# A change to a kernel

A Trainium2 kernel in raw Bass. Each change is traced through the code before it is run; then its result is given, and at the end why.

## The inputs

From the reference program:

~~~python
D_MODEL = 1024
BATCH = 1
SEQ = 2048
DEPTH = 2
CHUNK = 64
N_A_LAYERS = DEPTH // 2
N_B_LAYERS = DEPTH - N_A_LAYERS
RET_HEADS = 4
RET_QK_DIM = D_MODEL // RET_HEADS
RET_V_DIM = 2 * RET_QK_DIM
RET_WIDTH = RET_HEADS * RET_V_DIM
SWA_HEADS = 16
SWA_KV_HEADS = 2
SWA_GROUP = SWA_HEADS // SWA_KV_HEADS
SWA_HEAD_DIM = 64
SWA_WIDTH = SWA_HEADS * SWA_HEAD_DIM
WINDOW = 128
WINDOW_CHUNKS = WINDOW // CHUNK
ROPE_THETA = 10000.0
EPS = 1e-6
NEG_INF = -1e30
kernel_name = "yoco_retention_swa_sink_hybrid"
_drawn_inputs = setup_inputs
def setup_inputs(seed: int = 0) -> dict:
    key = jax.random.key(seed)
    ks = jax.random.split(key, 12)
    f32 = jnp.float32
    x = jax.random.normal(ks[0], (BATCH, SEQ, D_MODEL), f32)
    ret_norm = 1.0 + 0.02 * jax.random.normal(ks[1], (N_A_LAYERS, D_MODEL), f32)
    ret_w_in = jax.random.normal(ks[2], (N_A_LAYERS, D_MODEL, 2 * D_MODEL + 2 * RET_WIDTH), f32) * D_MODEL ** -0.5
    ret_w_out = jax.random.normal(ks[3], (N_A_LAYERS, RET_WIDTH, D_MODEL), f32) * RET_WIDTH ** -0.5
    kv_norm = 1.0 + 0.02 * jax.random.normal(ks[4], (D_MODEL,), f32)
    w_kv = jax.random.normal(ks[5], (D_MODEL, 2 * SWA_KV_HEADS * SWA_HEAD_DIM), f32) * D_MODEL ** -0.5
    swa_norm = 1.0 + 0.02 * jax.random.normal(ks[6], (N_B_LAYERS, D_MODEL), f32)
    swa_w_in = jax.random.normal(ks[7], (N_B_LAYERS, D_MODEL, 2 * SWA_WIDTH), f32) * D_MODEL ** -0.5
    swa_sinks = 2.0 + jax.random.normal(ks[8], (N_B_LAYERS, SWA_HEADS), f32)
    swa_w_out = jax.random.normal(ks[9], (N_B_LAYERS, SWA_WIDTH, D_MODEL), f32) * SWA_WIDTH ** -0.5
    final_norm = 1.0 + 0.02 * jax.random.normal(ks[10], (D_MODEL,), f32)
    return {"x": x, "ret_norm": ret_norm, "ret_w_in": ret_w_in, "ret_w_out": ret_w_out,
            "kv_norm": kv_norm, "w_kv": w_kv, "swa_norm": swa_norm, "swa_w_in": swa_w_in,
            "swa_sinks": swa_sinks, "swa_w_out": swa_w_out, "final_norm": final_norm}
def setup_inputs(seed=0):
    import zlib
    import numpy as np
    out = dict(_drawn_inputs(seed))
    spreads = {}
    factors = {'kv_norm': 8.0, 'swa_norm': 8.0, 'swa_sinks': 8.0, 'final_norm': 2.923}
    for name, (base, spread) in spreads.items():
        noise = np.random.default_rng([zlib.crc32(name.encode()), seed]).standard_normal(out[name].shape)
        drawn = base * np.exp(spread * noise) if base else spread * noise
        out[name] = __import__('jax').numpy.asarray(drawn.astype(out[name].dtype))
    for name, factor in factors.items():
        out[name] = (out[name] * factor).astype(out[name].dtype)
    return out
~~~

## The kernel

This version passes the check below. Parts that the changes do not touch are left out, as marked.

~~~python
from contextlib import ExitStack
import numpy as np
import concourse.bass as bass
from concourse import mybir
F32 = mybir.dt.float32
F32R = mybir.dt.float32r
I32 = mybir.dt.int32
ALU = mybir.AluOpType
ACT = mybir.ActivationFunctionType
AX_X = mybir.AxisListType.X
P = 128
SEQ, D = 2048, 1024
BT = 512
BLOCKS = SEQ // BT
TT = BT // P
KT = D // P
HEADS, DK, DV = 4, 256, 512
RC = 256
SH, SKV, SD = 16, 2, 64
CH = 64
NCH = BT // CH
EPS = 1e-6
RSQRT_STEPS = 15
NEG = -1e30
# ... lines 25 to 31 stand in the diff
        self.unit, self.credit = unit, credit
        self.total = HEADS * head + post
class Place:
    def __init__(self, section, b=0, h=None):
        self.section, self.b, self.h = section, b, h
    def __call__(self, c, n):
# ... lines 38 to 40 left out
        if self.section == "post":
            base += HEADS * c.head
        assert base > 0
        value = self.b * (c.total * c.unit) + base * c.unit
# ... lines 45 to 51 stand in the diff
        def count(name, **kw):
            return Count(ctx.enter_context(nc.semaphore(name)), **kw)
        ps = ctx.enter_context(nc.psum_tensor("ps", [P, 8, 512], F32))
        raw = [sb(f"raw{i}", [P, CHUNK]) for i in range(2)]
        whi = [sb(f"whi{i}", [P, CHUNK], F32R) for i in range(2)]
        wlo = [sb(f"wlo{i}", [P, CHUNK], F32R) for i in range(2)]
        hres = sb("hres", [P, TT, D])
        xhi = sb("xhi", [P, KT, BT], F32R)
        xlo = sb("xlo", [P, KT, BT], F32R)
# ... lines 61 to 65 left out
        cosa = sb("cosa", [P, 2, BT])
# ... lines 67 to 69 left out
        gain = sb("gain", [P, 3, KT])
# ... lines 71 to 96 left out
        fr = sb("fr", [P, 12288], F32R)
        qhl = [fr[:, i * 1024:(i + 1) * 1024].rearrange("p (d t) -> p d t", d=2) for i in range(2)]
        khl = [fr[:, 2048 + i * 1024:2048 + (i + 1) * 1024].rearrange("p (d t) -> p d t", d=2) for i in range(2)]
        shl = [fr[:, 2048 + i * 1024:2048 + (i + 1) * 1024].rearrange("p (c k q) -> p c k q", c=2, k=2) for i in range(2)]
        kthl = [fr[:, 4096 + i * 1024:4096 + (i + 1) * 1024].rearrange("p (t d) -> p t d", t=TT) for i in range(2)]
# ... lines 102 to 109 stand in the diff
        sinp = ff[:, 1024:2048].rearrange("p (d t) -> p d t", d=2)
        on = ff[:, 0:2048].rearrange("p (t e) -> p t e", t=TT)
        sg = ff[:, 2048:4096].rearrange("p (t e) -> p t e", t=TT)
        krot = ff[:, 4096:5120].rearrange("p (d t) -> p d t", d=2)
        smask = ff[:, 5120:6144].rearrange("p (c k) -> p c k", c=2)
        qt = ff[:, 0:4096].rearrange("p (i n f c) -> p i n f c", i=2, n=NCH, f=4)
        sgt = ff[:, 4096:8192].rearrange("p (f t) -> p f t", f=KT)
        probs = ff[:, 8192:9216].rearrange("p (a j k) -> p a j k", a=2, j=4)
        rrow = ff[:, 8192:8704]
        rdiag = ff[:, 8704:9216].rearrange("p (t k) -> p t k", t=TT)
        qrot = ff[:, 9216:9728]
# ... lines 121 to 126 stand in the diff
        squares = ff[:, 0:4096].rearrange("p (t d) -> p t d", t=TT)
# ... lines 128 to 133 stand in the diff
        ropes_loaded = count("ropes_loaded", post=2, unit=16, credit=2)
# ... lines 135 to 139 left out
        sq_added = count("x_squares_added", post=7, credit=7)
# ... lines 141 to 147 left out
        x_hi = count("x_hi", post=16, credit=8)
        x_lo = count("x_lo", post=16, credit=8)
# ... lines 150 to 156 stand in the diff
        rrow_done = count("inverse_rms_row_stored", post=1)
# ... lines 158 to 174 left out
        a_new = count("state_new", head=2, credit=1)
        r_hi = count("r_hi", head=2)
        r_lo = count("r_lo", head=2)
# ... lines 178 to 195 left out
        kv_mm = count("kv_tile", post=3)
# ... lines 197 to 206 left out
        q2_parts = count("q_rope_products", post=16)
# ... lines 208 to 214 stand in the diff
        qk_masked = count("qk_masked", post=2)
# ... lines 216 to 223 left out
        p_tr = count("probabilities_transposed", post=16)
# ... lines 225 to 231 stand in the diff
        h2_add = count("h_added_window", post=8, credit=5)
# ... lines 233 to 235 left out
        INITS, CONSTS = 7, 5
        passed = ctx.enter_context(nc.semaphore("waits_passed"))
        block = ctx.enter_context(nc.Block())
        def chunk_view(c, kt):
            return [w[c % 2][:, :].rearrange("p (k n) -> p k n", k=kt) for w in (whi, wlo)]
        @block.sync
        def _(sp):
            for dst, src in ((idt[:, :], ident), (tri[:, :], mask), (rcol[:, :], ret_cols),
                             (gain[:, :, :], gains), (sink[:, :, :], sinks)):
                sp.dma_start(dst, src).then_inc(consts.sem, 16)
            def load_chunk(at, c, src, width=CHUNK):
                sp.wait_ge(w_split.sem, at(w_split, c - 1))
                sp.dma_start(raw[c % 2][:, 0:width], src).then_inc(w_loaded[c % 2].sem, 16)
            sp.wait_ge(inits.sem, INITS)
            with sp.Fori(0, BLOCKS) as b:
                with sp.Fori(0, HEADS) as h:
                    at = Place("head", b, h)
                    for c in range(HEAD_CHUNKS):
# ... lines 254 to 264 stand in the diff
            pool.memset(kwin[:, :, :, :], 0.0).then_inc(inits.sem, 1)
# ... lines 266 to 269 left out
            for n, c in enumerate(credited):
# ... lines 271 to 282 stand in the diff
            def x_root(at):
# ... lines 284 to 286 left out
            with pool.Fori(0, BLOCKS) as b:
                with pool.Fori(0, HEADS) as h:
                    at = Place("head", b, h)
                    for c in range(HEAD_CHUNKS):
                        split_chunk(at, c)
                        if c == 5:
                            pool.wait_ge(o_var.sem, at(o_var, 1))
# ... lines 294 to 300 stand in the diff
            def three(dst, lhs, rhs, start, stop):
                pe.matmul(dst, lhs[0], rhs[0], start=start, stop=False)
                pe.matmul(dst, lhs[0], rhs[1], start=False, stop=False)
                return pe.matmul(dst, lhs[1], rhs[0], start=False, stop=stop)
            def over_tokens(t, bank, c, width, xs, first_kt, kts, start, stop):
                w = chunk_view(c, kts)
                for k in range(kts):
# ... lines 308 to 319 stand in the diff
                pe.wait_ge(sq_added.sem, at(sq_added, 7))
                for t in range(TT):
                    mm = pe.matmul(ps[:, 0, t:t + 1], sqacc[:, t * P:(t + 1) * P], ones[:, 0:1], start=True, stop=True)
# ... lines 323 to 328 left out
            pe.wait_ge(consts.sem, 16 * CONSTS)
# ... lines 330 to 332 left out
            with pe.Fori(0, BLOCKS) as b:
                with pe.Fori(0, HEADS) as h:
# ... lines 335 to 426 left out
                    for n in range(2):
                        pe.wait_ge(w_split.sem, at(w_split, 7 + n))
                        w = chunk_view(6 + n, 4)
                        for t in range(TT):
# ... lines 431 to 434 left out
                            mm.then_inc(out_mm.sem if t < 3 else w_used.sem, 1)
# ... lines 436 to 439 left out
                for k in range(KT):
                    if k == 4:
                        pe.wait_ge(h_add.sem, at(h_add, 0))
# ... lines 443 to 465 stand in the diff
                        mm.then_inc(w_used.sem, 1)
                def transpose_q(i, t):
                    pe.wait_ge(q2_rot.sem, at(q2_rot, 2 * (4 * i + t + 1)))
                    for f in range(4):
                        tr = pe.transpose(ps[:, (4 if i == 0 else 0) + t, f * P:(f + 1) * P],
                                          qrot[:, f * P:(f + 1) * P], idt[:, :])
                    tr.then_inc(q2_tr.sem, 1)
                pe.wait_ge(w_split.sem, at(w_split, Q0 + 1))
# ... lines 474 to 484 left out
                pe.wait_ge(w_split.sem, at(w_split, Q0 + 2))
# ... lines 486 to 488 left out
                query_tile(0, 1, 2)
# ... lines 490 to 507 stand in the diff
                    i, n = divmod(s, NCH)
                    if n == 0:
# ... lines 510 to 517 stand in the diff
                                       qt[:, i, n, 2 * r:2 * r + 2, :].rearrange("p f c -> p (f c)"),
                                       kwin[:, :, n // 2:n // 2 + step + 1:step, :], start=True, stop=True)
                    mm.then_inc(qk.sem, 1)
# ... lines 521 to 536 left out
                def window_out(n, half, t):
# ... lines 538 to 541 left out
                    if t == 3:
                        mm.then_inc(w_used.sem, 1)
                    elif half == 1:
                        mm.then_inc(o2_mm.sem, 1)
                def filler(s):
# ... lines 547 to 552 stand in the diff
                        if s == 2:
                            pe.wait_ge(w_split.sem, at(w_split, Q1 + 2))
# ... lines 555 to 567 stand in the diff
                        scores(s)
# ... lines 569 to 573 left out
                pe.wait_ge(w_split.sem, at(w_split, O0 + 2))
                pe.wait_ge(e_done.sem, at(e_done, 16))
                pe.wait_ge(y2.sem, at(y2, 32))
# ... lines 577 to 589 left out
        def _(act):
# ... lines 591 to 595 left out
            def load_xt(i, blk):
                act.dma_start(xt[:, 4 * i:4 * i + 4, :],
                              x_t[bass.ds(blk * P, P), i * 4 * BT:(i + 1) * 4 * BT].rearrange("p (k t) -> p k t", k=4)
                              ).then_inc(xt_loaded[i].sem, 16)
            def load_ropes(blk):
                act.dma_start(cosa[:, :, :], rope_a[bass.ds(blk * P, P), :].rearrange("p (a t) -> p a t", a=2)).then_inc(ropes_loaded.sem, 16)
                act.dma_start(cosb[:, :, :], rope_b[bass.ds(blk * P, P), :].rearrange("p (a t) -> p a t", a=2)).then_inc(ropes_loaded.sem, 16)
# ... lines 603 to 614 stand in the diff
                    act.wait_ge(xn_done.sem, at(xn_done, k + 1))
                    act.activation(xhi[:, k, :], xt[:, k, :], ACT.Copy, scale=gain[:, 0, k:k + 1]).then_inc(x_hi.sem, 1)
            load_xt(0, 0)
# ... lines 618 to 620 left out
            act.wait_ge(consts.sem, 16 * CONSTS)
# ... lines 622 to 624 left out
            with act.Fori(0, BLOCKS) as b:
                with act.Fori(0, HEADS) as h:
# ... lines 627 to 640 stand in the diff
                    act.wait_ge(s_mm.sem, at(s_mm, 2))
                    for c in range(2):
                        act.wait_ge(s_masked.sem, at(s_masked, c + 1))
                        act.activation(shl[0][:, c].rearrange("p k q -> p (k q)"), smask[:, c, :], ACT.Copy).then_inc(s_hi.sem, 1)
                    for t in range(TT):
                        if t < 3:
                            act.wait_ge(v_mm.sem, at(v_mm, t + 1))
                        else:
                            act.wait_ge(w_used.sem, at(w_used, 4))
                        act.sem_inc(passed, 1)
                        act.activation(vhl[0][:, t, :], ps[:, t, :], ACT.Copy, scale=col(t)).then_inc(v_hi.sem, 1)
# ... lines 652 to 663 left out
                    for t in range(TT):
                        if t < 3:
                            act.wait_ge(g_mm.sem, at(g_mm, t + 1))
                        else:
                            act.wait_ge(w_used.sem, at(w_used, 6))
# ... lines 669 to 671 left out
                    yt_to_hi(3)
# ... lines 673 to 680 stand in the diff
                act.wait_ge(v_carry.sem, at(v_carry, 1))
                for t in range(TT):
                    act.activation(vwin[:, 0, 1, t, :], ps[:, t, P:2 * P], ACT.Copy, scale=rstd[:, t:t + 1]).then_inc(v2_hi.sem, 1)
                act.wait_ge(k_tr.sem, at(k_tr, 1))
                act.wait_ge(k_carry.sem, at(k_carry, 1))
                for g in range(SKV):
                    rows = slice(g * SD, (g + 1) * SD)
                    for odd in range(2):
                        act.activation(kwin[rows, g, 6 * odd:6 * odd + 4, :],
                                       ps[rows, 0, :].rearrange("p (t o c) -> p t o c", t=TT, o=2)[:, :, odd, :],
                                       ACT.Copy).then_inc(k_win.sem, 1)
                act.wait_ge(rrow_mm.sem, at(rrow_mm, 1))
                act.activation(rrow, ps[:, 1, :], ACT.Copy).then_inc(rrow_done.sem, 1)
                def store_q(i, t):
                    act.wait_ge(q2_tr.sem, at(q2_tr, 4 * i + t + 1))
# ... lines 696 to 708 stand in the diff
                    if s >= 1 and s < 17:
# ... lines 710 to 712 left out
                        act.activation(pthl[0][:, (s - 1) % 2, :], ps[:, 6, :], ACT.Copy).then_inc(pt_hi.sem, 1)
                    if s < 16:
# ... lines 715 to 720 left out
                        act.wait_ge(sd_done.sem, at(sd_done, s + 1))
# ... lines 722 to 742 stand in the diff
                act.dma_start(fn[:, :], fnorm.partition_broadcast(P)).then_inc(fn_loaded.sem, 16)
                square_sums(at, 4)
                for t in range(TT):
                    act.wait_ge(fin.sem, at(fin, t + 1))
                    act.dma_start(out[bass.ds(b * BT + t * P, P), :], hres[:, t, :]).then_inc(out_stored.sem, 16)
# ... lines 748 to 753 left out
        def _(dve):
            def less_hi(dst, src, hi, c):
                return dve.tensor_tensor(dst, src, hi.bitcast(F32), ALU.subtract).then_inc(c.sem, 1)
            def scaled_less_hi(dst, src, scale, hi, c):
                return dve.scalar_tensor_tensor(dst, src, scale, hi.bitcast(F32), ALU.mult, ALU.subtract).then_inc(c.sem, 1)
            def inverse_root(at, n, squares):
# ... lines 760 to 767 left out
                for i in range(3):
                    src, dst = nwb, rstd if i == 2 else nwb
# ... lines 770 to 809 left out
            with dve.Fori(0, BLOCKS) as b:
                with dve.Fori(0, HEADS) as h:
                    at = Place("head", b, h)
# ... lines 813 to 820 stand in the diff
                        dve.tensor_tensor(sinp, ps[:, 2 * n:2 * n + 2, :], cosa[:, 1:2, :].broadcast_to(both), ALU.mult).then_inc(rope_mul.sem, 1)
                        dve.wait_ge(rope_mul.sem, at(rope_mul, 2 * n + 2))
                        dve.tensor_tensor(dst[:, 0, :], rot[:, 0, :], sinp[:, 1, :], ALU.subtract).then_inc(rope_rot.sem, 1)
                        dve.tensor_tensor(dst[:, 1, :], rot[:, 1, :], sinp[:, 0, :], ALU.add).then_inc(rope_rot.sem, 1)
                    dve.wait_ge(ropes_loaded.sem, at(ropes_loaded, 0))
                    dve.wait_ge(w_used.sem, at(w_used, 1))
# ... lines 827 to 831 left out
                    dve.wait_ge(w_used.sem, at(w_used, 2))
                    rope(1, krot)
# ... lines 834 to 839 stand in the diff
                    for c in range(2):
                        dve.wait_ge(s_mm.sem, at(s_mm, c + 1))
                        dve.tensor_tensor(smask[:, c, :], ps[:, 4 + c, :], tri[:, :], ALU.mult).then_inc(s_masked.sem, 1)
# ... lines 843 to 909 left out
# ... lines 910 to 923 stand in the diff
                                      ps[:, 0:4, 0:P].rearrange("p t (g c) -> p t g c", g=4),
                                      cosb[:, a, :].rearrange("p (t c) -> p t c", t=TT).unsqueeze(2).broadcast_to([P, TT, 4, 32]),
                                      ALU.mult).then_inc(k_parts.sem, 1)
# ... lines 927 to 929 left out
                dve.tensor_tensor(r[:, :, 0, :], r[:, :, 0, :], q[:, :, 1, :], ALU.subtract).then_inc(k_rot.sem, 1)
# ... lines 931 to 937 left out
                def rope_q(i, t):
                    m = 4 * i + t
# ... lines 940 to 946 stand in the diff
# ... lines 947 to 949 left out
                    else:
                        dve.wait_ge(q2_rot.sem, at(q2_rot, 2 * m))
                    src = ps[:, (4 if i == 0 else 0) + t, :].rearrange("p (g c) -> p g c", c=32)
                    r, q = qrot, qsin
                    for dst, a in ((r, 0), (q, 1)):
                        dve.tensor_tensor(dst.rearrange("p (g c) -> p g c", c=32), src,
                                          cosb[:, a, t * 32:(t + 1) * 32].unsqueeze(1).broadcast_to([P, 16, 32]),
                                          ALU.mult).then_inc(q2_parts.sem, 1)
                    dve.wait_ge(q2_parts.sem, at(q2_parts, 2 * m + 2))
                    r, q = halves(r, 8), halves(q, 8)
# ... lines 960 to 974 stand in the diff
                    src = ps[:, 4 + s % 2, :].rearrange("p (j k) -> p j k", j=4)
                    dve.wait_ge(qk.sem, at(qk, s + 1))
                    if n == 0:
                        dve.wait_ge(nprev_set.sem, at(nprev_set, 0))
                        dve.tensor_scalar(src[:, :, CH:2 * CH], src[:, :, CH:2 * CH], nprev[:, 0:1], None, ALU.add).then_inc(qk_masked.sem, 1)
# ... lines 980 to 983 left out
                    dve.tensor_reduce(mx[:, :], src, AX_X, ALU.max).then_inc(mx_done.sem, 1)
# ... lines 985 to 989 left out
                def probabilities(s):
# ... lines 991 to 997 left out
                    dve.tensor_tensor(probs[:, s % 2], probs[:, s % 2], rinv[:, :].unsqueeze(2).broadcast_to([P, 4, P]), ALU.mult).then_inc(p_done.sem, 1)
                def gate(s):
                    i, n = divmod(s, NCH)
# ... lines 1001 to 1009 stand in the diff
                for s in range(18):
                    if s < 16:
                        row_max(s)
                    if 1 <= s < 17:
                        dve.wait_ge(pt_hi.sem, at(pt_hi, s))
                        less_hi(pthl[1][:, (s - 1) % 2, :], ps[:, 6, :], pthl[0][:, (s - 1) % 2, :], pt_lo)
# ... lines 1016 to 1030 stand in the diff
                def add_to_h2(n, t):
                    if t < 3:
                        dve.wait_ge(o2_mm.sem, at(o2_mm, 3 * n + t + 1))
                    else:
                        dve.wait_ge(w_used.sem, at(w_used, O0 + 3 + n))
# ... lines 1036 to 1056 left out
def tables():
# ... lines 1058 to 1063 left out
    rope_a = cs.reshape(P, 2, BLOCKS, BT).transpose(2, 0, 1, 3).reshape(BLOCKS * P, 2 * BT)
    cs = np.stack(rope(SD), axis=0)
    rope_b = cs.reshape(2, BLOCKS, TT, P, 32).transpose(1, 3, 0, 2, 4).reshape(BLOCKS * P, 2 * TT * 32)
    j, k, i = np.arange(P)[:, None, None], np.arange(2)[None, :, None], np.arange(RC)[None, None, :]
    mask = (k * P + j <= i).astype(np.float32).reshape(P, 2 * RC)
    cols = np.zeros((P, HEADS, 16))
    for h in range(HEADS):
        g = 1.0 - 2.0 ** (-5.0 - h)
        for t in range(TT):
            row = (t % 2) * P + np.arange(P)
# ... lines 1074 to 1078 left out
def lay_out(inputs):
# ... lines 1080 to 1082 left out
    qh, vh = slice(0, 4), slice(4, 8)
    chunks = []
    for h in range(HEADS):
        chunks += [a[:, :, h * DK:(h + 1) * DK], a[:, :, D + h * DK:D + (h + 1) * DK]]
        for base in (2 * D, 2 * D + HEADS * DV):
            chunks += [a[:, s, base + h * DV:base + (h + 1) * DV] for s in (qh, vh)]
        chunks += [o[:, 4 * h:4 * h + 4, n * 512:(n + 1) * 512] for n in range(2)]
    swa = inputs["swa_w_in"][0].reshape(D, 2, SKV, SH // SKV, SD).transpose(0, 1, 3, 2, 4).reshape(D, 2 * D)
# ... lines 1091 to 1110 stand in the diff
    from concourse.bass_utils import run_bass_kernel_spmd as run
    nc = bacc.Bacc("TRN2", target_bir_lowering=False, num_devices=1, dynamic_dma_scratch_size=1024)
    given = {k: np.asarray(v) for k, v in inputs.items()}
# ... lines 1114 to 1117 left out
    build(nc, out=res, **aps)
    r = run(nc, [{f"in_{k}": v for k, v in arrays.items()}], core_ids=[0])
    return r.results[0]["out_0"].reshape(1, SEQ, D)
~~~

## The check

Each version is built for the chip and then run in the instruction-level simulator with its race detector on. The run must end, and the outputs must be finite and agree with the reference within bounds. A version can fail by a data race, a semaphore race, a deadlock, NaN or inf, wrong values, a read of memory that it has not written, or a refusal by the build. The simulator fills memory that was never written with NaN and refuses most reads of bytes that still belong to an earlier tile.

## Change 1, to the kernel above

~~~diff
--- before.py
+++ after.py
@@ -25,7 +25,9 @@
 CHUNK = 2048
 HEAD_CHUNKS = 8
 POST_CHUNKS = 14
-KV_A, KV_B, Q0, G0, Q1, O0 = 0, 1, 2, 4, 8, 10
+KV, Q0, Q1, O0 = 0, 1, 5, 10
+GATE_CHUNK = [3, 3, 4, 4, 7, 7, 8, 9]
+HALF_CHUNKS = (8, 9)
 class Count:
     def __init__(self, sem, head=0, post=0, unit=1, credit=0):
         self.sem, self.head, self.post = sem, head, post
@@ -45,7 +47,7 @@
         if self.section == "head" and c.head:
             value = value + self.h * (c.head * c.unit)
         return value
-def build(nc, x, x_t, stream, kv_stream, rope_a, rope_b, mask, ident, ret_cols, gains, sinks, fnorm, out):
+def build(nc, x, x_t, stream, rope_a, rope_b, mask, ident, ret_cols, gains, sinks, fnorm, out):
     with ExitStack() as ctx:
         def sb(name, shape, dt=F32):
             return ctx.enter_context(nc.sbuf_tensor(name, shape, dt))
@@ -102,8 +104,7 @@
         vhl = [fr[:, 6144 + i * 2048:6144 + (i + 1) * 2048].rearrange("p (t e) -> p t e", t=TT) for i in range(2)]
         ythl = [fr[:, 6144 + i * 2048:6144 + (i + 1) * 2048].rearrange("p (e t) -> p e t", e=4) for i in range(2)]
         rhl = [fr[:, 10240 + i * 1024:10240 + (i + 1) * 1024].rearrange("p (d e) -> p d e", d=2) for i in range(2)]
-        kvx = [fr[:, i * 4096:(i + 1) * 4096].rearrange("p (k t) -> p k t", k=KT) for i in range(2)]
-        y2hl = kvx
+        y2hl = [fr[:, i * 4096:(i + 1) * 4096].rearrange("p (k t) -> p k t", k=KT) for i in range(2)]
         pthl = [fr[:, 8192 + i * 1024:8192 + (i + 1) * 1024].rearrange("p (a c) -> p a c", a=2) for i in range(2)]
         ff = sb("ff", [P, 10240])
         rot = ff[:, 0:1024].rearrange("p (d t) -> p d t", d=2)
@@ -121,6 +122,7 @@
         qsin = ff[:, 9728:10240]
         fn = ff[:, 9216:10240]
         xt = ff[:, 0:4096].rearrange("p (k t) -> p k t", k=KT)
+        held = ff[:, 0:2048].rearrange("p (f t) -> p f t", f=4)
         sqacc = ff[:, 8192:8704]
         xrow = sqacc
         sqtmp = ff[:, 9216:10240].rearrange("p (a t) -> p a t", a=2)
@@ -128,6 +130,7 @@
         consts = count("consts_loaded")
         inits = count("memory_initialised")
         w_loaded = [count(f"w_loaded{i}", head=4, post=7, unit=16) for i in range(2)]
+        w_scaled = count("w_scaled", post=10)
         w_hi = count("w_hi", head=8, post=14)
         w_split = count("w_split", head=8, post=14, credit=2)
         w_used = count("w_used", head=8, post=14, credit=2)
@@ -150,7 +153,6 @@
         sq_sum = count("sq_sum", post=8)
         rsqrt_step = count("rsqrt_step", post=2 * RSQRT_STEPS)
         ht_done = count("h_transposed", post=8)
-        kvx_lo = count("kvx_lo", post=8)
         cosb_scaled = count("cosb_scaled", post=1)
         rdiag_done = count("inverse_rms_spread", post=1)
         rrow_mm = count("inverse_rms_row", post=1)
@@ -208,7 +210,7 @@
         q2_rot = count("q_rotated", post=16)
         q2_tr = count("q_transposed", post=8)
         q2_out = count("q_stored", post=8)
-        g2_mm = count("gate_tile", post=4)
+        g2_mm = count("gate_tile", post=3)
         g2_scaled = count("gate_scaled", post=8)
         g2_silu = count("gate_silu", post=8)
         qk = count("qk", post=16)
@@ -225,7 +227,8 @@
         pt_hi = count("pt_hi", post=16)
         pt_lo = count("pt_lo", post=16)
         pv = count("pv", post=16)
-        y2 = count("gated", post=32)
+        y2 = count("pv_read", post=32)
+        y2_gated = count("held_gated", post=4)
         y2_hi = count("y2_hi", post=8)
         y2_lo = count("y2_lo", post=8)
         o2_mm = count("window_out_tile", post=6)
@@ -254,11 +257,13 @@
                         load_chunk(at, c, stream[bass.ds(h * (HEAD_CHUNKS * P) + c * P, P), :])
                 at = Place("post", b)
                 for c in range(POST_CHUNKS):
-                    if c < 2:
-                        load_chunk(at, c, kv_stream[c * P:(c + 1) * P, :], CHUNK // 2)
+                    row = HEADS * HEAD_CHUNKS + c - (c > HALF_CHUNKS[0])
+                    src = stream[row * P:(row + 1) * P, :]
+                    if c in HALF_CHUNKS:
+                        half = c - HALF_CHUNKS[0]
+                        load_chunk(at, c, src[:, half * CHUNK // 2:(half + 1) * CHUNK // 2], CHUNK // 2)
                     else:
-                        first = (HEADS * HEAD_CHUNKS + c - 2) * P
-                        load_chunk(at, c, stream[first:first + P, :])
+                        load_chunk(at, c, src)
         @block.gpsimd
         def _(pool):
             pool.memset(state[:, :], 0.0).then_inc(inits.sem, 1)
@@ -271,12 +276,28 @@
                 pool.memset(junk[:, n:n + 1], 0.0).then_inc(c.sem, c.credit * c.unit)
             pool.memset(junk[:, len(credited):len(credited) + 1], 0.0).then_inc(inits.sem, 1)
             pool.wait_ge(inits.sem, INITS)
+            pool.wait_ge(consts.sem, 16 * CONSTS)
             def split_chunk(at, c, width=CHUNK):
                 pool.wait_ge(w_loaded[c % 2].sem, at(w_loaded[c % 2], c // 2 + 1))
                 pool.wait_ge(w_used.sem, at(w_used, c - 1))
                 pool.sem_inc(passed, 1)
                 src = raw[c % 2][:, 0:width]
                 hi, lo = whi[c % 2][:, 0:width], wlo[c % 2][:, 0:width]
+                pool.tensor_scalar(hi, src, 1.0, 1.0, ALU.mult, ALU.mult).then_inc(w_hi.sem, 1)
+                pool.wait_ge(w_hi.sem, at(w_hi, c + 1))
+                pool.tensor_tensor(lo, src, hi.bitcast(F32), ALU.subtract).then_inc(w_split.sem, 1)
+            def split_chunk_with_gain(at, c, norm, first_kt, kts, width=CHUNK):
+                pool.wait_ge(w_loaded[c % 2].sem, at(w_loaded[c % 2], c // 2 + 1))
+                pool.wait_ge(w_used.sem, at(w_used, c - 1))
+                pool.sem_inc(passed, 1)
+                src = raw[c % 2][:, 0:width]
+                hi, lo = whi[c % 2][:, 0:width], wlo[c % 2][:, 0:width]
+                tiles = src.rearrange("p (k n) -> p k n", k=kts)
+                for k in range(kts):
+                    ins = pool.tensor_scalar(tiles[:, k, :], tiles[:, k, :], gain[:, norm, first_kt + k:first_kt + k + 1], 1.0, ALU.mult, ALU.mult)
+                ins.then_inc(w_scaled.sem, 1)
+                pool.wait_ge(w_scaled.sem, at(w_scaled, c + 1))
+                pool.sem_inc(passed, 1)
                 pool.tensor_scalar(hi, src, 1.0, 1.0, ALU.mult, ALU.mult).then_inc(w_hi.sem, 1)
                 pool.wait_ge(w_hi.sem, at(w_hi, c + 1))
                 pool.tensor_tensor(lo, src, hi.bitcast(F32), ALU.subtract).then_inc(w_split.sem, 1)
@@ -294,7 +315,12 @@
                             pool.tensor_tensor(ors[:, :], ov2[:, :], mhalf[:, :], ALU.pow).then_inc(o_rstd.sem, 1)
                 at = Place("post", b)
                 for c in range(POST_CHUNKS):
-                    split_chunk(at, c, CHUNK // 2 if c < 2 else CHUNK)
+                    if c >= O0:
+                        split_chunk(at, c)
+                    elif c in (Q0, Q0 + 1, Q1, Q1 + 1):
+                        split_chunk_with_gain(at, c, 2, 4 * ((c - Q0) % 2), 4)
+                    else:
+                        split_chunk_with_gain(at, c, 1 if c == KV else 2, 0, KT, CHUNK // 2 if c in HALF_CHUNKS else CHUNK)
                 x_root(at)
         @block.tensor
         def _(pe):
@@ -308,12 +334,6 @@
                     tok = slice(t * P, (t + 1) * P)
                     mm = three(ps[:, bank, 0:width], [v[:, first_kt + k, tok] for v in xs],
                                [v[:, k, 0:width] for v in w], start and k == 0, stop and k == kts - 1)
-                return mm
-            def over_features(f, bank, c, xs):
-                w = [v[c % 2][:, :].rearrange("p (k n) -> p k n", k=KT) for v in (whi, wlo)]
-                for k in range(KT):
-                    mm = three(ps[:, bank, :], [v[:, k, f * P:(f + 1) * P] for v in w],
-                               [v[:, k, :] for v in xs], k == 0, k == KT - 1)
                 return mm
             xs = [xhi, xlo]
             def next_square_sums(at):
@@ -443,23 +463,18 @@
                     for t in range(TT):
                         tr = pe.transpose(ps[:, k, t * P:(t + 1) * P], hres[:, t, k * P:(k + 1) * P], idt[:, :])
                     tr.then_inc(ht_done.sem, 1)
-                pe.wait_ge(kvx_lo.sem, at(kvx_lo, 4))
-                pe.wait_ge(x_lo.sem, at(x_lo, 4))
-                for c in (KV_A, KV_B):
-                    pe.wait_ge(w_split.sem, at(w_split, c + 1))
-                    if c == KV_B:
-                        pe.wait_ge(kvx_lo.sem, at(kvx_lo, 8))
-                        pe.wait_ge(x_lo.sem, at(x_lo, 8))
-                    w = [v[c % 2][:, 0:CHUNK // 2].rearrange("p (k n) -> p k n", k=4) for v in (whi, wlo)]
+                pe.wait_ge(w_split.sem, at(w_split, KV + 1))
+                w = chunk_view(KV, KT)
+                for k in range(KT):
+                    if k in (0, 4, 5, 6, 7):
+                        pe.wait_ge(x_lo.sem, at(x_lo, max(k + 1, 4)))
                     for t in range(TT):
-                        for k in range(4):
-                            mm = three(ps[:, t, 0:256], [v[:, 4 * c + k, t * P:(t + 1) * P] for v in kvx],
-                                       [v[:, k, :] for v in w], c == 0 and k == 0, c == 1 and k == 3)
-                        if c == 1 and t < 3:
-                            mm.then_inc(kv_mm.sem, 1)
-                    mm.then_inc(w_used.sem, 1)
+                        mm = three(ps[:, t, 0:256], [v[:, k, t * P:(t + 1) * P] for v in xs],
+                                   [v[:, k, :] for v in w], k == 0, k == KT - 1)
+                        if k == KT - 1:
+                            mm.then_inc(kv_mm.sem if t < 3 else w_used.sem, 1)
                 def query_tile(i, half, t):
-                    mm = over_tokens(t, (4 if i == 0 else 0) + t, half, BT, xs, 4 * half, 4, half == 0, half == 1)
+                    mm = over_tokens(t, (4 if i == 0 else 0) + t, Q0 + half, BT, xs, 4 * half, 4, half == 0, half == 1)
                     if half == 1 and t < 3:
                         mm.then_inc(q2_mm.sem, 1)
                     elif t == 3:
@@ -490,18 +505,25 @@
                 transpose_q(0, 1)
                 query_tile(0, 1, 3)
                 transpose_q(0, 2)
-                for f in range(KT):
-                    c = G0 + f // 2
-                    if f % 2 == 0:
+                def gate_half(f, half):
+                    c = GATE_CHUNK[f]
+                    if half == 0 and GATE_CHUNK[f - 1] != c:
                         pe.wait_ge(w_split.sem, at(w_split, c + 1))
+                    width = CHUNK // 2 if c in HALF_CHUNKS else CHUNK
+                    w = [v[c % 2][:, 0:width].rearrange("p (k n) -> p k n", k=KT) for v in (whi, wlo)]
+                    col = 0 if c in HALF_CHUNKS else (f % 2) * P
+                    for k in range(4 * half, 4 * half + 4):
+                        mm = three(ps[:, f % 4, :], [v[:, k, col:col + P] for v in w],
+                                   [v[:, k, :] for v in xs], k == 0, k == KT - 1)
+                    if half == 1:
+                        mm.then_inc(g2_mm.sem if f in (0, 2, 4) else w_used.sem, 1)
+                for f in range(4):
                     if f == 0:
                         pe.wait_ge(k_win.sem, at(k_win, 4))
                     if f == 1:
                         pe.wait_ge(rrow_done.sem, at(rrow_done, 1))
-                    if f >= 4:
-                        pe.wait_ge(g2_scaled.sem, at(g2_scaled, f - 3))
-                    mm = over_features(f % 2, f % 4, c, xs)
-                    mm.then_inc(g2_mm.sem if f % 2 == 0 else w_used.sem, 1)
+                    gate_half(f, 0)
+                    gate_half(f, 1)
                     if f == 0:
                         transpose_q(0, 3)
                 def scores(s):
@@ -510,8 +532,6 @@
                         pe.wait_ge(q2_out.sem, at(q2_out, 4 * (i + 1)))
                     if s >= 2:
                         pe.wait_ge(e_done.sem, at(e_done, s - 1))
-                    elif s == 0:
-                        pe.wait_ge(g2_scaled.sem, at(g2_scaled, 8))
                     step = 6 if n % 2 else 5
                     for r in range(2):
                         mm = pe.matmul(ps[:, 4 + s % 2, r * 256:(r + 1) * 256],
@@ -547,6 +567,7 @@
                     if s == 0:
                         pe.wait_ge(w_split.sem, at(w_split, Q1 + 1))
                     if s < 2:
+                        pe.wait_ge(g2_scaled.sem, at(g2_scaled, 2 * s + 2))
                         query_tile(1, 0, 2 * s)
                         query_tile(1, 0, 2 * s + 1)
                     elif s < 6:
@@ -555,13 +576,18 @@
                         query_tile(1, 1, s - 2)
                         if s >= 3:
                             transpose_q(1, s - 3)
-                    elif s == 6:
-                        transpose_q(1, 3)
-                    elif s >= 14:
+                    elif s < 14:
+                        f, half = divmod(s - 6 + 8, 2)
+                        if s == 6:
+                            transpose_q(1, 3)
+                        if half == 0:
+                            pe.wait_ge(q2_out.sem, at(q2_out, f + 1))
+                        gate_half(f, half)
+                    else:
                         if s == 14:
                             pe.wait_ge(w_split.sem, at(w_split, O0 + 1))
                             pe.wait_ge(y2_lo.sem, at(y2_lo, 4))
-                            pe.wait_ge(q2_out.sem, at(q2_out, 8))
+                        pe.wait_ge(g2_scaled.sem, at(g2_scaled, s - 14 + 5))
                         window_out(0, 0, s - 14)
                 for s in range(16 + 2):
                     if s < 16:
@@ -603,12 +629,13 @@
             def load_x(blk):
                 act.dma_start(hres[:, :, :], x[bass.ds(blk * BT, BT), :].rearrange("(t p) d -> p t d", p=P)).then_inc(x_loaded.sem, 16)
             def next_squares(at):
-                for k in range(KT):
+                for n in range(KT):
+                    k = (n + 4) % KT
                     if k % 4 == 0:
                         act.wait_ge(xt_loaded[k // 4].sem, at(xt_loaded[k // 4], 1))
-                    if k >= 3:
-                        act.wait_ge(sq_added.sem, at(sq_added, k - 2))
-                    dst = sqacc if k == 0 else sqtmp[:, k % 2, :]
+                    if n >= 3:
+                        act.wait_ge(sq_added.sem, at(sq_added, n - 2))
+                    dst = sqacc if n == 0 else sqtmp[:, n % 2, :]
                     act.activation(dst, xt[:, k, :], ACT.Square).then_inc(sq_done.sem, 1)
             def next_hi(at, first):
                 for k in range(KT):
@@ -627,14 +654,14 @@
                     at = Place("head", b, h)
                     col = lambda n: rcol[:, bass.ds(h * 16 + n, 1)]
                     st = state[:, bass.ds(h * (2 * DV), 2 * DV)]
-                    act.wait_ge(a_new.sem, at(a_new, 0))
                     act.wait_ge(o_mm.sem, at(o_mm, 0))
-                    act.sem_inc(passed, 1)
-                    act.activation(rhl[0].rearrange("p d e -> p (d e)"), st, ACT.Copy, scale=col(12)).then_inc(r_hi.sem, 1)
                     act.wait_ge(rope_rot.sem, at(rope_rot, 2))
                     act.activation(qhl[0], rot, ACT.Copy).then_inc(q_hi.sem, 1)
                     act.wait_ge(rope_rot.sem, at(rope_rot, 4))
                     act.activation(khl[0], krot, ACT.Copy).then_inc(k_hi.sem, 1)
+                    act.wait_ge(a_new.sem, at(a_new, 0))
+                    act.sem_inc(passed, 1)
+                    act.activation(rhl[0].rearrange("p d e -> p (d e)"), st, ACT.Copy, scale=col(12)).then_inc(r_hi.sem, 1)
                     act.wait_ge(kt_mm.sem, at(kt_mm, 1))
                     act.activation(kthl[0].rearrange("p t d -> p (t d)"), ps[:, 6:8, :].rearrange("p a c -> p (a c)"),
                                    ACT.Copy).then_inc(kt_hi.sem, 1)
@@ -673,8 +700,7 @@
                 at = Place("post", b)
                 for k in range(KT):
                     act.wait_ge(ht_done.sem, at(ht_done, k + 1))
-                    act.activation(kvx[0][:, k, :], ps[:, k, :], ACT.Copy, scale=gain[:, 1, k:k + 1])
-                    act.activation(xhi[:, k, :], ps[:, k, :], ACT.Copy, scale=gain[:, 2, k:k + 1]).then_inc(x_hi.sem, 1)
+                    act.activation(xhi[:, k, :], ps[:, k, :], ACT.Copy).then_inc(x_hi.sem, 1)
                 square_sums(at, 0)
                 act.activation(kwin[:, :, 5, :], kwin[:, :, 9, :], ACT.Copy).then_inc(k_carry.sem, 1)
                 act.wait_ge(k_parts.sem, at(k_parts, 2))
@@ -696,13 +722,13 @@
                     act.activation(qt[:, i, 2 * t:2 * t + 2, :, :],
                                    ps[:, (4 if i == 0 else 0) + t, :].rearrange("p (f n c) -> p n f c", f=4, n=2),
                                    ACT.Copy, scale=SD ** -0.5).then_inc(q2_out.sem, 1)
-                for t in range(3):
-                    store_q(0, t)
-                for f in range(KT):
+                def gate_silu(f):
                     act.wait_ge(g2_scaled.sem, at(g2_scaled, f + 1))
                     act.activation(sgt[:, f, :], sgt[:, f, :], ACT.Silu).then_inc(g2_silu.sem, 1)
-                    if f == 0:
-                        store_q(0, 3)
+                for t in range(TT):
+                    store_q(0, t)
+                for f in range(4):
+                    gate_silu(f)
                 def split_y(f):
                     act.activation(y2hl[0][:, f, :], sgt[:, f, :], ACT.Copy).then_inc(y2_hi.sem, 1)
                 for s in range(18):
@@ -722,21 +748,22 @@
                         act.activation(esk[:, s % 2, :], sd[:, s % 2, :], ACT.Exp).then_inc(e_done.sem, 1)
                     if 4 <= s < 8:
                         store_q(1, s - 4)
+                    if s == 16:
+                        for f in range(4, 8):
+                            gate_silu(f)
                     if 10 <= s < 14:
                         if s == 10:
                             act.wait_ge(y2.sem, at(y2, 16))
                         split_y(s - 10)
-                    if s == 9:
-                        act.wait_ge(qk.sem, at(qk, 8))
-                        load_xt(0, b + 1)
                     if s == 16:
                         act.wait_ge(qk.sem, at(qk, 16))
                         load_xt(1, b + 1)
                         act.wait_ge(q2_rot.sem, at(q2_rot, 16))
                         load_ropes(b + 1)
-                act.wait_ge(y2.sem, at(y2, 32))
                 for f in range(4, 8):
+                    act.wait_ge(y2_gated.sem, at(y2_gated, f - 3))
                     split_y(f)
+                load_xt(0, b + 1)
                 next_squares(at)
                 next_hi(at, 8)
                 act.wait_ge(sq_added.sem, at(sq_added, 7))
@@ -813,8 +840,6 @@
                     col = lambda n, m=1: rcol[:, bass.ds(h * 16 + n, m)]
                     st = state[:, bass.ds(h * (2 * DV), 2 * DV)]
                     r_flat = [r.rearrange("p d e -> p (d e)") for r in rhl]
-                    dve.wait_ge(r_hi.sem, at(r_hi, 1))
-                    scaled_less_hi(r_flat[1], st, col(12), r_flat[0], r_lo)
                     def rope(n, dst):
                         both = [P, 2, BT]
                         dve.tensor_tensor(rot, ps[:, 2 * n:2 * n + 2, :], cosa[:, 0:1, :].broadcast_to(both), ALU.mult).then_inc(rope_mul.sem, 1)
@@ -834,6 +859,8 @@
                     dve.wait_ge(rope_rot.sem, at(rope_rot, 4))
                     dve.wait_ge(k_hi.sem, at(k_hi, 1))
                     less_hi(khl[1], krot, khl[0], k_lo)
+                    dve.wait_ge(r_hi.sem, at(r_hi, 1))
+                    scaled_less_hi(r_flat[1], st, col(12), r_flat[0], r_lo)
                     dve.wait_ge(kt_hi.sem, at(kt_hi, 1))
                     less_hi(kthl[1].rearrange("p t d -> p (t d)"), ps[:, 6:8, :].rearrange("p a c -> p (a c)"),
                             kthl[0].rearrange("p t d -> p (t d)"), kt_lo)
@@ -910,14 +937,13 @@
                 dve.tensor_copy(vwin[SD:P, :, 0, 0, :], vwin[SD:P, :, 1, 3, :].bitcast(F32)).then_inc(v_carry.sem, 1)
                 for k in range(KT):
                     dve.wait_ge(x_hi.sem, at(x_hi, k + 1))
-                    scaled_less_hi(kvx[1][:, k, :], ps[:, k, :], gain[:, 1, k:k + 1], kvx[0][:, k, :], kvx_lo)
-                    scaled_less_hi(xlo[:, k, :], ps[:, k, :], gain[:, 2, k:k + 1], xhi[:, k, :], x_lo)
+                    less_hi(xlo[:, k, :], ps[:, k, :], xhi[:, k, :], x_lo)
                 inverse_root(at, 0, 4)
                 tab = cosb[:, :, :].rearrange("p a (t c) -> p a t c", t=TT)
                 dve.tensor_tensor(tab, tab, rstd[:, :].unsqueeze(1).unsqueeze(3).broadcast_to([P, 2, TT, 32]),
                                   ALU.mult).then_inc(cosb_scaled.sem, 1)
                 spread(rstd, rdiag_done)
-                dve.wait_ge(w_used.sem, at(w_used, 2))
+                dve.wait_ge(w_used.sem, at(w_used, KV + 1))
                 dve.wait_ge(cosb_scaled.sem, at(cosb_scaled, 1))
                 for dst, a in ((qrot, 0), (qsin, 1)):
                     dve.tensor_tensor(dst.rearrange("p (t g c) -> p t g c", t=TT, g=4),
@@ -940,7 +966,7 @@
                     if t < 3:
                         dve.wait_ge(q2_mm.sem, at(q2_mm, 3 * i + t + 1))
                     else:
-                        dve.wait_ge(w_used.sem, at(w_used, 4 if i == 0 else 10))
+                        dve.wait_ge(w_used.sem, at(w_used, (Q0 if i == 0 else Q1) + 2))
                     if m == 0:
                         dve.wait_ge(k_tr.sem, at(k_tr, 1))
                     if m >= 1:
@@ -960,15 +986,15 @@
                     dve.tensor_tensor(r[:, :, 0, :], r[:, :, 0, :], q[:, :, 1, :], ALU.subtract).then_inc(q2_rot.sem, 1)
                     dve.tensor_tensor(r[:, :, 1, :], r[:, :, 1, :], q[:, :, 0, :], ALU.add).then_inc(q2_rot.sem, 1)
                 def scale_gate(f):
-                    if f % 2 == 0:
+                    if f in (0, 2, 4):
                         dve.wait_ge(g2_mm.sem, at(g2_mm, f // 2 + 1))
                     else:
-                        dve.wait_ge(w_used.sem, at(w_used, G0 + f // 2 + 1))
+                        dve.wait_ge(w_used.sem, at(w_used, GATE_CHUNK[f] + 1))
                     dve.tensor_tensor(sgt[:, f, :], ps[:, f % 4, :], rrow, ALU.mult).then_inc(g2_scaled.sem, 1)
                 for t in range(TT):
                     rope_q(0, t)
                 dve.wait_ge(rrow_done.sem, at(rrow_done, 1))
-                for f in range(KT):
+                for f in range(4):
                     scale_gate(f)
                 def row_max(s):
                     i, n = divmod(s, NCH)
@@ -1001,9 +1027,12 @@
                     dve.wait_ge(pv.sem, at(pv, s + 1))
                     for g in range(SKV):
                         rows = slice(g * SD, (g + 1) * SD)
-                        y = sgt[rows, 4 * i:4 * i + 4, n * CH:(n + 1) * CH].rearrange("p (r f) c -> p r f c", r=2)
                         o = ps[rows, 7, :].rearrange("p (r g f c) -> p r g f c", r=2, g=2, f=2)[:, :, g]
-                        dve.tensor_tensor(y, o, y, ALU.mult).then_inc(y2.sem, 1)
+                        to = (sgt if i == 0 else held)[rows, 0:4, n * CH:(n + 1) * CH].rearrange("p (r f) c -> p r f c", r=2)
+                        if i == 0:
+                            dve.tensor_tensor(to, o, to, ALU.mult).then_inc(y2.sem, 1)
+                        else:
+                            dve.tensor_copy(to, o).then_inc(y2.sem, 1)
                 def split_y(f):
                     dve.wait_ge(y2_hi.sem, at(y2_hi, f + 1))
                     less_hi(y2hl[1][:, f, :], sgt[:, f, :], y2hl[0][:, f, :], y2_lo)
@@ -1016,15 +1045,22 @@
                     if s < 16:
                         probabilities(s)
                     if s >= 2:
+                        if s == 10:
+                            dve.wait_ge(qk.sem, at(qk, 8))
                         gate(s - 2)
                     if 2 <= s < 6:
                         rope_q(1, s - 2)
+                    if s in (8, 10, 12, 14):
+                        scale_gate(s // 2)
                     if 10 <= s < 14:
                         if s == 10:
                             dve.wait_ge(y2.sem, at(y2, 16))
                         split_y(s - 10)
                 dve.memset(nprev[:, :], 0.0).then_inc(nprev_set.sem, 1)
                 dve.wait_ge(y2.sem, at(y2, 32))
+                dve.wait_ge(g2_silu.sem, at(g2_silu, 8))
+                for f in range(4, 8):
+                    dve.tensor_tensor(sgt[:, f, :], held[:, f - 4, :], sgt[:, f, :], ALU.mult).then_inc(y2_gated.sem, 1)
                 for f in range(4, 8):
                     split_y(f)
                 add_next_squares(at)
@@ -1091,20 +1127,20 @@
     b = swa.reshape(KT, P, 2 * D).transpose(1, 0, 2)
     rows = inputs["swa_w_out"][0].reshape(SKV, SH // SKV, SD, D).transpose(1, 0, 2, 3).reshape(D, D)
     w = rows.reshape(KT, P, D).transpose(1, 0, 2)
-    chunks += [b[:, s, 0:512] for s in (qh, vh)]
-    chunks += [b[:, :, D + j * 256:D + (j + 1) * 256] for j in range(4)]
-    chunks += [b[:, s, 512:1024] for s in (qh, vh)]
+    kv = inputs["w_kv"].reshape(KT, P, -1).transpose(1, 0, 2)
+    gate = lambda first, tiles: b[:, :, D + first * P:D + (first + tiles) * P]
+    chunks += [kv] + [b[:, s, 0:512] for s in (qh, vh)] + [gate(0, 2), gate(2, 2)]
+    chunks += [b[:, s, 512:1024] for s in (qh, vh)] + [gate(4, 2)]
+    chunks += [np.stack([gate(6, 1), gate(7, 1)], axis=1)]
     chunks += [w[:, s, n * 512:(n + 1) * 512] for s in (qh, vh) for n in range(2)]
     stream = np.concatenate([c.reshape(P, CHUNK) for c in chunks], axis=0)
-    kv = inputs["w_kv"].reshape(KT, P, -1).transpose(1, 0, 2)
-    kv_stream = np.concatenate([kv[:, s].reshape(P, CHUNK // 2) for s in (qh, vh)], axis=0)
     gains = np.stack([v.reshape(KT, P).T for v in (inputs["ret_norm"][0], inputs["kv_norm"], inputs["swa_norm"][0])], axis=1)
     s = inputs["swa_sinks"][0].reshape(SKV, 2, 2, 2).transpose(3, 1, 2, 0).reshape(2, 1, 8)
     sinks = np.broadcast_to(s, (2, CH, 8)).reshape(P, 2, 4)
     x = inputs["x"][0]
     x_t = x.reshape(BLOCKS, BT, KT, P).transpose(0, 3, 2, 1).reshape(BLOCKS * P, KT * BT)
     x_t = np.concatenate([x_t, x_t[-P:]], axis=0)
-    return {"x": np.concatenate([x, x[-BT:]], axis=0), "x_t": x_t, "stream": stream, "kv_stream": kv_stream, "gains": gains, "sinks": sinks,
+    return {"x": np.concatenate([x, x[-BT:]], axis=0), "x_t": x_t, "stream": stream, "gains": gains, "sinks": sinks,
             "fnorm": inputs["final_norm"]}
 def kernel(**inputs):
     import concourse.bacc as bacc
~~~

### Trace

1. Hunks in order.
- Constants: KV=0, Q0=1, Q1=5, O0=10; `GATE_CHUNK`; half chunks 8 and 9.
- `build` loses `kv_stream`; kvx becomes y2hl only; `held = ff[:, 0:2048]` is added.
- Counts: `w_scaled` post=10, kvx_lo gone, `g2_mm` post=3, `y2_gated` post=4.
- SP: stream rows and half loads. Pool: `split_chunk_with_gain` and a consts wait.
- PE: KV loop runs k outer; `query_tile` parity is Q0+half; `gate_half`; gates 4..7 move into `filler`.
- ACT: rotated squares; rhl copy later; unscaled xhi; silu 4..7 at s=16; `load_xt(0)` later.
- DVE: r_lo later; plain xlo; `scale_gate(4..7)` at s=8,10,12,14; `gate` copies to `held`; late gated product.
- Host: chunk order.

2. Do the rows match? The list gives kv, q, q, g01, g23, q, q, g45, stack(g6,g7), then four out chunks: 13 rows after 32. Row is 32+c-(c>8): c=8 and c=9 both give 40, c=10 gives 41, c=13 gives 44, the last. The stack is (P,2,8,128), so half 0 holds g6 for all k. Matched.

3. Gains on Pool: KV tiles are [P,8,256] with norm 1. Q chunks 1,2,5,6 give first_kt 0,4,0,4. Half chunks are [P,8,128]. `gain` is loaded behind `consts.sem, 16 * CONSTS`. The copy to hi waits `w_scaled` c+1; c=0..9 gives ten increments, equal to post=10. Each Q7 core serves the same partitions in every instruction here, and the last scaling carries the increment. A raw refill waits w_split at c-1. These lines hold.

4. w_used order on PE: KV(1), Q0 halves(2,3), f=1(4), f=3(5), Q1 halves at s=1 and s=5 (6,7), f=5(8), f=6(9), f=7(10), out 11..14. DVE waits are 1, Q0+2=3, Q1+2=7, and `GATE_CHUNK[f] + 1` = 4,5,8,9,10. All agree. g2_mm rises for f=0,2,4, three times. Pool chunk 10 needs w_used 9, given at s=11, before PE's wait at s=14. No cycle there.

5. KV accumulation: k outer, t inner, banks 0..3, one group per bank. k=0 waits x_lo 4, so banks 0..3 are read out; k=4..7 wait 5..8. Each group's start clears only its own bank. Correct.

6. PE banks in the window: Q1 tiles reuse banks 0..3 after g2_scaled 2 and 4. `gate_half` at s=6 is f=4 half 0, bank 0, after q2_out 5; at s=13 it is f=7 half 1. ACT stores q at s=4..7, so q2_out 8 is met before f=7. Out tiles at s=14..17 wait g2_scaled 5..8, all supplied by DVE by s=14. No deadlock or bank conflict shows here.

7. `held` covers qt i=0. Its first write is gate(8) at s=10, behind `dve.wait_ge(qk.sem, at(qk, 8))`, so scores 0..7 are done. `load_xt(0, b + 1)` follows the loop that waits y2_gated up to 4, by which time held is consumed. The held read waits y2 32 and g2_silu 8. Closed.

8. xhi for the next block is written after y2_gated 4, which needs g2_silu 8, g2_scaled 8 and w_used 10: gate 7 has read xhi. Squares start at k=4 and wait xt_loaded[1], then [0] at k=0; the buffers go by n. Closed.

9. The moved `scale_gate` reads `rrow`. Are these bytes still alive at s=8? `rrow = ff[:, 8192:8704]`, and `probs = ff[:, 8192:9216]` viewed as [a=2, j=4, k=128]: `probs[:, 0]` is ff 8192:8704, exactly `rrow`. ACT stores rrow once per block. Before the change all eight scalings ran before the s loop. Now f=0..3 do, while f=4..7 run inside it.

10. First trips: at s=0, `probabilities(0)` executes `dve.tensor_tensor(probs[:, s % 2], probs[:, s % 2], rinv...)` and overwrites rrow. s=2,4,6 do so again. At s=8 the DVE order is row_max(8), pthl low part, probabilities(8) writing probs[:,0] with a `p_done` increment, gate(6), then scale_gate(4) reading rrow. The operand is attention probabilities of step 8, not inverse RMS. s=10,12,14 repeat this. No printed line restores rrow. Gates 4..7 would therefore be wrong in value, finite.

11. Is that read ordered after the write? Between the probs write of s=8 and scale_gate(4), the DVE waits are pv at 7, which concerns step 6, and g2_mm 3, given by PE at its s=7 filler. Neither depends on the ninth p_done. The Trainium skill's VectorE page says the DRAIN does not make a same-engine read-after-write safe. It also measures one intervening op as removing the stale read, and gate(6) puts two in between. That is a measurement of data, while the kernel's own practice waits for such pairs even across many instructions: `nprev_set`, `q2_parts`, `rope_mul`, and y2 16 before `split_y`. This pair has no wait, so a detector working by semaphores would see an unordered read after a write. The other three reads have the same gap: at s=10 the waits are qk 8, pv 9 and w_used 8, none covering p_done 11.

12. Does another engine touch the slot? The exp lines are left out. Step 10 follows row_max(10), which DVE issues after scale_gate(4), so no overlap is evident.

13. The rhl move: its write still waits o_mm 0 and a_new 0, and DVE waits r_hi 1 before r_lo. rhl at 10240 meets neither khl nor kthl. PE's r waits are in left-out lines. Nothing is found there.

14. Weighing: the certain fault is rrow sharing bytes with probs[:,0], read after being overwritten on every schedule. It gives wrong values at the end of the run. The same read has no wait after the DVE write of those bytes, which the race detector should meet first, in block 0 at s=8. The forecast is a data race, with wrong values as the close alternative if same-engine pairs are taken as ordered.

Verdict before the run: it fails with a data race (chance of passing: 3 in 100).

### Result

The version failed with a data race.

~~~text
RaceCondition: Single-core race (core 0)
READ(ff) without proper synchronization with prior op WRITE(ff) which is DVE instruction #387, but this READ is only synchronized with DVE instructions through #386.
Prior Instruction I-3911 : DVE TensorTensor wait:S[denominator_inverse]>=R[DVE_tmp_3461] out=[dt.float32@ff_set+8192:[[10240, 128], [1, 512]]] in=[dt.float32@ff_set+8192:[[10240, 128], [1, 512]], dt.float32@rinv_set:[[4, 128], [1, 4], [0, 128]]] op=AluOpType.mult  update:S[probabilities]++1
Current Instruction I-3918 : DVE TensorTensor wait:S[gate_tile]>=R[DVE_tmp_3915] out=[dt.float32@ff_set+6144:[[10240, 128], [1, 512]]] in=[dt.float32@ps_set:[[4096, 128], [1, 512]], dt.float32@ff_set+8192:[[10240, 128], [1, 512]]] op=AluOpType.mult  update:S[gate_scaled]++1
~~~

## Trying a fix

Steps 9 to 11 found this. I-3911 (#387, `S[probabilities]++1`) writes ff+8192 as `probs[:, 0]`; I-3918 (`S[gate_scaled]++1`) reads it as `rrow`, covered only through #386. A wait would leave wrong values; `rrow` needs bytes kept until `scale_gate(7)`: `cosa[:, 0, :]`, idle until `load_ropes`.

~~~diff
--- before.py
+++ after.py
@@ -117,5 +117,5 @@
         sgt = ff[:, 4096:8192].rearrange("p (f t) -> p f t", f=KT)
         probs = ff[:, 8192:9216].rearrange("p (a j k) -> p a j k", a=2, j=4)
-        rrow = ff[:, 8192:8704]
+        rrow = cosa[:, 0, :]
         rdiag = ff[:, 8704:9216].rearrange("p (t k) -> p t k", t=TT)
         qrot = ff[:, 9216:9728]
~~~

ACT has waited `rope_rot` 4 of the last head before it stores `rrow`, so the printed reads of `cosa` are over. At s=16 `gate_silu` waits `g2_scaled` 8 before `load_ropes` overwrites it. No count or space total changes. The risks are a left-out use of `cosa` between the heads and that load, which is unlikely since its tables are for `rope`, and a second fault hidden by the first. Passing is likely. Chance of passing: 84 in 100.

The patched version passed the check.

The passing run confirms the new home for `rrow`; the patched version was not run on a chip. The patch cures both the missing order and the lost values. It adds no wait and gives up no printed overlap or part of the change. "idle until `load_ropes`" rests partly on left-out lines; the run found no conflict there. The printed lines show no other place to mend.

## Why change 1 failed

A same-engine read-after-write on VectorE needs a wait or an explicit drain: the message shows it for this pair, and the Trainium skill's VectorE page says that the DRAIN after each op does not make it safe. Before the change all eight `scale_gate` calls ran ahead of the `s` loop, so neither the wait nor the shared bytes mattered. On a chip gates 4..7 would be scaled by probabilities, so values would be wrong on any order (not run).

The trace in hindsight. The forecast was right. Steps 9 to 11 decided it and hold; step 14 ranked the race first. The message settles the doubt whether same-engine pairs count as ordered. Step 12 rested on left-out exp lines, and step 13 left PE's r waits unread. The wrong values of step 10 did not show in the failing run, which stopped first at the race; the patched version has neither fault, since `rrow` no longer lies in `probs`.

To carry over. When a change moves reads of a buffer that is a view of a shared arena into a later loop, compare its byte range with every view that loop writes, and check both the lifetime and the wait. When the buffer is then rehomed, check what refills its new home.
